# A change to a kernel

A Trainium2 kernel in Tile. Each change is traced through the code before it is run; then its result is given, and at the end why.

## The inputs

From the reference program:

~~~python
D_MODEL = 1024
BATCH = 1
SEQ = 1024
DEPTH = 1
DEC_BATCH = 8
DEC_SEQ = 8
PAST_LEN = 8192
PAGE_SIZE = 128
SSD_EXPAND = 2
SSD_WIDTH = SSD_EXPAND * D_MODEL
SSD_HEAD_DIM = 64
SSD_HEADS = SSD_WIDTH // SSD_HEAD_DIM
SSD_GROUPS = 8
SSD_HEADS_PER_GROUP = SSD_HEADS // SSD_GROUPS
SSD_STATE = 128
SSD_CONV = 4
SSD_CHUNK = 128
SSD_CONV_DIM = SSD_WIDTH + 2 * SSD_GROUPS * SSD_STATE
S5_WIDTH = D_MODEL
S5_GROUP_SIZE = 16
S5_GROUPS = S5_WIDTH // S5_GROUP_SIZE
S5_STATE = 64
DT_MIN = 0.001
DT_MAX = 0.1
NORM_EPS = 1e-6
PROJ_SIZES = (SSD_WIDTH, SSD_CONV_DIM, SSD_HEADS, S5_WIDTH, S5_WIDTH, D_MODEL, D_MODEL)
PROJ_DIM = sum(PROJ_SIZES)
kernel_name = 'hybrid_ssd_s5_gated_decode_step'
_first_inputs = setup_inputs
_narrow_inputs = setup_inputs
~~~

The reference program's inputs, by name, type and shape:

~~~text
x_prompt: float32 [1, 1024, 1024]
x_sample: float32 [8, 8, 1024]
state_conv: float32 [1, 8, 3, 4096]
state_ssm: float32 [1, 8, 32, 64, 128]
state_s5_re: float32 [1, 8, 64, 64]
state_s5_im: float32 [1, 8, 64, 64]
norm_w: float32 [1, 1024]
w_in: float32 [1, 1024, 10272]
conv_w: float32 [1, 4, 4096]
conv_b: float32 [1, 4096]
dt_bias: float32 [1, 32]
A_log: float32 [1, 32]
D_ssd: float32 [1, 32]
ssd_norm_w: float32 [1, 2048]
w_down_ssd: float32 [1, 2048, 1024]
lam_re: float32 [1, 64, 64]
lam_im: float32 [1, 64, 64]
log_dt: float32 [1, 64]
B_re: float32 [1, 64, 64, 16]
B_im: float32 [1, 64, 64, 16]
C_re: float32 [1, 64, 16, 64]
C_im: float32 [1, 64, 16, 64]
D_s5: float32 [1, 1024]
w_glu: float32 [1, 1024, 1024]
b_glu: float32 [1, 1024]
w_down_s5: float32 [1, 1024, 1024]
w_out: float32 [1, 1024, 1024]
final_norm_w: float32 [1024]
~~~

## The kernel

This version passes the check below. Parts that the changes do not touch are left out, as marked.

~~~python
import math
from contextlib import ExitStack
import numpy as np
import concourse.bacc as bacc
import concourse.bass as bass
import concourse.tile as tile
from concourse import mybir
from concourse.bass_utils import run_bass_kernel_spmd
F32 = mybir.dt.float32
F32R = mybir.dt.float32r
I32 = mybir.dt.int32
AF = mybir.ActivationFunctionType
ALU = mybir.AluOpType
MUL, ADD, SUB, MAX, MIN = ALU.mult, ALU.add, ALU.subtract, ALU.max, ALU.min
P = 128
TOK = 1088
BLOCKS = ((0, 512), (512, 288), (800, 288))
HALF, QTR = 544, 272
LAG = 4
RATE_S5, RATE_SSD = 1.45, 1.5
WARM = 14
EPS = 1e-6
NOSYNC = mybir.DependencyInfo(mybir.DependencyClass.NoSync, mybir.DependencyReason.DATA)
NEG = -1e30
W_GLU, W_DS5, W_DSSD, W_OUT = 80, 88, 96, 112
C_ID, C_TRI, C_NEG, C_STRI, C_SNEG, C_SBLK, C_SB8, C_EYE, C_ONE, C_R4 = 0, 128, 256, 384, 448, 512, 576, 584, 600, 728
NCONST = 732
K_NW, K_CW, K_CB, K_SNW, K_BG, K_DS, K_D5, K_DTB, K_AL, K_FW = 0, 8, 136, 168, 184, 192, 208, 216, 248, 280
NPACK = 288
class Ordered:
    def __init__(self, tc, engine):
        self.tc, self.engine, self.last = tc, engine, None
    def __getattr__(self, name):
        f = getattr(self.engine, name)
        def call(*args, **kw):
            ins = f(*args, **kw).ins
            if self.last is not None:
                self.tc.add_manual_dep(ins, self.last.name, NOSYNC, reason="order")
            self.last = ins
        return call
class Kernel:
    def __init__(self, ctx, tc, a):
        self.ctx, self.tc, self.a, self.nc = ctx, tc, a, tc.nc
        self.n = 0
        self.pe = Ordered(tc, tc.nc.tensor)
        self.sync0 = Ordered(tc, tc.nc.sync)
        self.side = []
        self.credit = 0.0
    def pool(self, name, side=None, **kw):
        p = self.tc.tile_pool(name=name, bufs=1, side=side, reuse_waits="tile", **kw)
        return p
    def name(self, s):
        self.n += 1
        return f"{s}_{self.n}"
    def t(self, pool, shape, tag, bufs=1, dt=F32):
        return pool.tile(shape, dt, tag=tag, bufs=bufs, name=self.name(tag))
    def mm(self, *args, **kw):
        self.pe.matmul(*args, **kw)
    def tr(self, *args):
        self.pe.transpose(*args)
    def psum(self, tag):
        bufs = {"d": 3, "t": 2, "y": 2, "s": 1}[tag]
        return self.pp.tile([P, 512], F32, tag=tag, bufs=bufs, name=self.name("ps" + tag))
    def rsqrt_steps(self, pool, v, shape, tag, V):
        y = self.t(pool, shape, tag + "y")
        w = self.t(pool, shape, tag + "w")
        V.tensor_scalar(y.bitcast(I32), v.bitcast(I32), 1, None, op0=ALU.logical_shift_right)
        yield y
        V.tensor_scalar(y.bitcast(I32), y.bitcast(I32), -1, 0x5F3759DF, op0=MUL, op1=ADD)
        yield y
        V.tensor_scalar(v, v, -0.5, None, op0=MUL)
        yield y
        for _ in range(3):
            V.tensor_tensor(w, v, y, op=MUL)
            yield y
            V.tensor_tensor(w, w, y, op=MUL)
            yield y
            V.scalar_tensor_tensor(y, w, 1.5, y, op0=ADD, op1=MUL)
            yield y
    def rsqrt(self, pool, v, shape, tag, V=None):
        for y in self.rsqrt_steps(pool, v, shape, tag, V or self.nc.vector):
            pass
        return y
    def weights(self, idx, sync=None, S=None, V=None, width=P):
        nc = self.nc
        raw = self.t(self.wp, [P, 8, width], "raw", 2)
        hi = self.t(self.wp, [P, 8, width], "whi", 2, F32R)
        lo = self.t(self.wp, [P, 8, width], "wlo", 2, F32R)
        (sync or nc.sync).dma_start(raw, self.a["wt"][idx] if idx is not None else self.a["wdt"])
        if S is None:
            self.split((hi, lo, raw), nc.scalar, nc.vector)
        return hi, lo, raw
    @staticmethod
    def split(w, S, V):
        hi, lo, raw = w
        S.copy(hi, raw)
        V.tensor_tensor(lo, raw, hi.bitcast(F32), op=SUB)
    def dense(self, idx, xh, xl, evac, width=P, blocks=BLOCKS, w=None):
        wh, wl, _ = w or self.weights(idx, width=width)
        n = 8
        for bi, (b0, nb) in enumerate(blocks):
            ps = self.psum("d")
            for k in range(n):
                for j, (l, m) in enumerate(((wh, xh), (wl, xh), (wh, xl))):
                    self.mm(ps[:width, :nb], l[:, k % 8], m[k][:, b0:b0 + nb],
                            start=k == 0 and j == 0, stop=k == n - 1 and j == 2)
            evac(bi, b0, nb, ps[:width, :nb])
            yield
    def drive(self, main, rate=0.0):
        for _ in main:
            self.credit += rate
            while self.credit >= 1:
                self.credit -= 1
                self.stage()
    def stage(self):
        while self.side:
            try:
                next(self.side[0])
                return True
            except StopIteration:
                self.side.pop(0)
        return False
    def flush(self):
        while self.stage():
            pass
        self.credit = 0.0
    def cmul(self, E, tmp, shape, ore, oim, ar, ai, br, bi, tag="cm"):
        for o, x, y, op in ((ore, br, bi, SUB), (oim, bi, br, ADD)):
            t1 = self.t(tmp, shape, tag + "1")
            t2 = self.t(tmp, shape, tag + "2")
            E.tensor_tensor(t1, ar, x, op=MUL)
            E.tensor_tensor(t2, ai, y, op=MUL)
            E.tensor_tensor(o, t1, t2, op=op)
    def setup(self):
        nc, ctx = self.nc, self.ctx
        self.cp = ctx.enter_context(self.pool("const", side="left"))
        self.wp = ctx.enter_context(self.pool("weights", side="left"))
        self.sg = ctx.enter_context(self.pool("stage", side="left"))
        self.pp = ctx.enter_context(self.pool("psum", space=bass.MemoryType.PSUM))
        self.dp = ctx.enter_context(self.tc.tile_pool(name="dram", bufs=1, space=bass.MemoryType.DRAM))
        self.cn = self.t(self.cp, [P, NCONST], "cn")
        self.pk = self.t(self.cp, [P, NPACK], "pk")
        cn = self.cn
        self.ident = cn[:, C_ID:C_ID + P]
        self.tri = cn[:, C_TRI:C_TRI + P]
        self.neg = cn[:, C_NEG:C_NEG + P]
        self.ones = cn[:, C_ONE:C_ONE + P]
        self.d = {}
        for nm, sh in (("cs", [32, TOK]), ("yz", [16, P, TOK]), ("ssq", [8, TOK]), ("rs", [8, TOK]),
                       ("sz5", [8, P, TOK]), ("ta", [8, P, TOK]), ("tb", [8, P, TOK]), ("mb", [8, P, TOK])):
            self.d[nm] = [self.dp.tile(sh[1:], F32, tag=f"{nm}{i}", name=f"d_{nm}{i}") for i in range(sh[0])] \
                if len(sh) == 3 else self.dp.tile(sh, F32, tag=nm, name=f"d_{nm}")
    def zt(self):
        return self.t(self.sg, [P, 512], "zt", 3)
    def norm_in(self, tiles, dst):
        nc, a, pk = self.nc, self.a, self.pk
        V, S, G = Ordered(self.tc, nc.vector), Ordered(self.tc, nc.scalar), Ordered(self.tc, nc.gpsimd)
        self.hh = [self.t(self.hp, [P, TOK], f"hh{k}", dt=F32R) for k in range(8)]
        self.hl = [self.t(self.hp, [P, TOK], f"hl{k}", dt=F32R) for k in range(8)]
        with ExitStack() as st:
            p0 = st.enter_context(self.pool("p0", side="left"))
            sync = self.sync0
            wu = self.t(p0, [P, P], "wu")
            G.memset(wu, 0.0)
            on = self.t(p0, [P, 32], "on")
            G.memset(on, 1.0)
            acc = self.psum("s")
            for _ in range(WARM):
                self.mm(acc[:, :P], wu, wu, start=True, stop=True)
            xr = {}
            def load(h, k):
                x = xr[h, k] = self.t(p0, [P, HALF], "x", 16)
                sync.dma_start(x, a["xt"][:, k, HALF * h:HALF * h + HALF])
            def weight(idx):
                raw = self.t(self.wp, [P, 8, P], "raw", 2)
                sync.dma_start(raw, a["wt"][idx])
                return self.t(self.wp, [P, 8, P], "whi", 2, F32R), self.t(self.wp, [P, 8, P], "wlo", 2, F32R), raw
            sync.dma_start(pk, a["pk"])
            ws = [weight(tiles[0])]
            load(0, 0)
            load(0, 1)
            ws.append(weight(tiles[1]))
            for k in range(2, 8):
                load(0, k)
            sync.dma_start(self.cn, a["cn"])
            for k in range(8):
                load(1, k)
            nw = lambda k: pk[:, K_NW + k:K_NW + k + 1]
            sl = lambda h: slice(HALF * h, HALF * h + HALF)
            sq = {}
            def split(k, h, E=V):
                x, hi, lo = xr[h, k], self.hh[k][:, sl(h)], self.hl[k][:, sl(h)]
                S.activation(hi, x, AF.Copy, scale=nw(k))
                E.scalar_tensor_tensor(lo, x, nw(k), hi.bitcast(F32), op0=MUL, op1=SUB)
            def square(k, h, E):
                t = sq[h, k] = self.t(p0, [P, HALF], "sq", 8)
                if E is S:
                    S.activation(t, xr[h, k], AF.Square)
                else:
                    E.tensor_tensor(t, xr[h, k], xr[h, k], op=MUL)
            W = HALF // 4
            def add(k, h):
                for j in range(4):
                    self.mm(acc[32 * j:32 * j + 32, :W], on, sq[h, k][:, W * j:W * j + W], start=k == 0, stop=k == 7)
            bank = {}
            def product(j, h, k):
                wh, wl, _ = ws[j]
                for b in range(2):
                    if k == 0:
                        bank[j, h, b] = self.psum("tdyddtydtdyddtyd"[4 * h + 2 * (j % 2) + b])
                    c = slice(HALF * h + QTR * b, HALF * h + QTR * b + QTR)
                    for i, (l, m) in enumerate(((wh, self.hh), (wl, self.hh), (wh, self.hl))):
                        self.mm(bank[j, h, b][:, :QTR], l[:, k], m[k][:, c], start=k + i == 0, stop=k == 7 and i == 2)
            rsb = self.t(p0, [P, TOK], "rsb")
            half = {}
            def norms(h):
                v = self.t(p0, [P, W], "v", 2)
                V.tensor_scalar(v, acc[:, :W], 1.0 / 1024, EPS, op0=MUL, op1=ADD)
                yield
                for rs in self.rsqrt_steps(p0, v, [P, W], "r", V):
                    yield
                ex = half[h] = self.t(p0, [P, 4, W], "ex", 2)
                V.tensor_tensor(ex, rs.unsqueeze(1).to_broadcast([P, 4, W]),
                                self.cn[:, C_R4:C_R4 + 4].unsqueeze(2).to_broadcast([P, 4, W]), op=MUL)
            def spread(h):
                for b in range(2):
                    ps = self.psum("y")
                    self.mm(ps[:, :QTR], self.ones, half[h][:, 2 * b:2 * b + 2].rearrange("p j w -> p (j w)"), start=True, stop=True)
                    S.copy(rsb[:, HALF * h + QTR * b:HALF * h + QTR * b + QTR], ps[:, :QTR])
            def gates(h):
                todo = []
                for j in range(2):
                    for b in range(2):
                        c = slice(HALF * h + QTR * b, HALF * h + QTR * b + QTR)
                        z, th = self.t(p0, [P, QTR], "z", 4), self.t(p0, [P, QTR], "th", 4)
                        V.tensor_tensor(z, bank[j, h, b][:, :QTR], rsb[:, c], op=MUL)
                        S.activation(th, z, AF.Tanh, scale=0.5)
                        todo.append((j, c, z, th))
                        yield
                for j, c, z, th in todo:
                    V.scalar_tensor_tensor(z, th, 1.0, z, op0=ADD, op1=MUL)
                    sync.dma_start(dst[j][:, c], z)
                    yield
            def scale(k, h):
                (G if k % 2 else V).tensor_tensor(xr[h, k], xr[h, k], rsb[:, sl(h)], op=MUL)
            def finish(h):
                scale(0, h)
                for k in range(8):
                    if k < 7:
                        scale(k + 1, h)
                        yield
                    split(k, h)
                    yield
            def weight_split(j, k0, k1):
                wh, wl, raw = (x[:, k0:k1] for x in ws[j])
                S.copy(wh, raw)
                V.tensor_tensor(wl, raw, wh.bitcast(F32), op=SUB)
            def mix(*gens, n=(1, 1)):
                gens = list(gens)
                while any(gens):
                    for i, g in enumerate(gens):
                        for _ in range(n[i]):
                            if g and next(g, 1):
                                gens[i] = None
                                break
            def some(g, n):
                for _ in range(n):
                    next(g, None)
            weight_split(0, 0, 2)
            split(0, 0)
            weight_split(0, 2, 8)
            split(1, 0)
            weight_split(1, 0, 8)
            for k in range(2, 8):
                split(k, 0)
            for k in range(8):
                square(k, 0, S if k in (3, 5, 7) else G)
            for k in range(5):
                split(k, 1)
            for j, k in ((0, 0), (0, 1), (1, 0), (1, 1)):
                product(j, 0, k)
            for k in range(2, 8):
                product(0, 0, k)
                product(1, 0, k)
                if k > 3:
                    add(k - 4, 0)
            for k in range(4, 8):
                add(k, 0)
            nA = norms(0)
            some(nA, 3)
            for k in range(5, 8):
                some(nA, 2)
                split(k, 1)
            some(nA, 99)
            for k in range(8):
                square(k, 1, S if k in (3, 5, 7) else G)
            for k in range(6):
                product(0, 1, k)
            spread(0)
            for k in range(6, 8):
                product(0, 1, k)
            gA = gates(0)
            some(gA, 8)
            for k in range(8):
                add(k, 1)
            nB, fA = norms(1), finish(0)
            ws.append(weight(tiles[2]))
            weight_split(2, 0, 8)
            mix(nB, fA)
            for k in range(6):
                product(1, 1, k)
            spread(1)
            for k in range(6, 8):
                product(1, 1, k)
            ws.append(weight(tiles[3]))
            some(fA, 4)
            gB = gates(1)
            some(gB, 8)
            weight_split(3, 0, 8)
            some(fA, 99)
            for _ in finish(1):
                pass
        for h in range(2):
            for k in range(8 + LAG):
                for j, kk in ((2, k), (3, k - LAG)):
                    if 0 <= kk < 8:
                        product(j, h, kk)
                        if kk == 7:
                            for b in range(2):
                                self.silu_evac(dst[j], HALF * h + QTR * b, bank[j, h, b][:, :QTR])
                if h == 1 and k % 2:
                    yield
    def decays(self, p):
        nc, pk, cn = self.nc, self.pk, self.cn
        V, S = nc.vector, nc.scalar
        cp = self.cp
        W = 288
        keep = lambda nm, w=W: self.t(cp, [P, w], nm)
        self.dt, self.ncs, self.dec = keep("dt"), keep("ncs"), keep("dec")
        self.etot, self.etots = keep("etot", 256), keep("etots", 256)
        if True:
            dts = self.t(p, [32, 1115], "xc", 8)
            b1, b2 = (self.t(p, [P, TOK], "ysb", 2) for _ in range(2))
            yield from self.dense(None, self.hh, self.hl,
                                  lambda bi, b0, nb, ps: S.copy(dts[:, b0:b0 + nb], ps), width=32)
            yield
            ps = self.psum("t")
            for c in range(9):
                n = P if c < 8 else 64
                self.tr(ps[:n, c * 32:(c + 1) * 32], dts[:, c * P:c * P + n], self.ident[:32, :32])
            dt = self.dt
# ... lines 352 to 409 left out
    def conv_tile(self, p, idx, mt, out):
        nc = self.nc
        V, S, G = nc.vector, nc.scalar, nc.gpsimd
# ... lines 413 to 416 left out
        def evac(bi, b0, nb, ps):
            if bi < 2:
                S.copy(xp[:, 3 + b0:3 + b0 + nb], ps)
            else:
# ... lines 421 to 424 left out
                xc = self.t(p, [P, 1115], "xc", 8)
                cw = lambda j: self.cwh[:, mt * 4 + j:mt * 4 + j + 1]
                W = 1112
                S.activation(xc[:, :W], xp[:, 3:], AF.Identity, bias=self.cwh[:, 128 + mt:129 + mt], scale=cw(3))
                for j in (2, 1, 0):
                    V.scalar_tensor_tensor(xc[:, :W], xp[:, j:j + W], cw(j), xc[:, :W], op0=MUL, op1=ADD)
                S.activation(xp[:, :W], xc[:, :W], AF.Tanh)
                V.scalar_tensor_tensor(xc[:, :W], xp[:, :W], 1.0, xc[:, :W], op0=ADD, op1=MUL)
                out.append(xc)
        yield from self.dense(idx, self.hh, self.hl, evac)
    def gate_tile(self, p, idx, out):
        nc = self.nc
        sz = self.t(p, [P, TOK], "sz", 3)
        out.append(sz)
        def evac(bi, b0, nb, ps):
            th = self.zt()
            nc.scalar.activation(th[:, :nb], ps, AF.Tanh, scale=0.5)
            nc.vector.scalar_tensor_tensor(sz[:, b0:b0 + nb], th[:, :nb], 1.0, ps, op0=ADD, op1=MUL)
        yield from self.dense(idx, self.hh, self.hl, evac)
    def silu_evac(self, dst, b0, ps):
        nc, nb = self.nc, ps.shape[1]
        th = self.zt()
        nc.scalar.activation(th[:, :nb], ps, AF.Tanh, scale=0.5)
        nc.vector.scalar_tensor_tensor(th[:, :nb], th[:, :nb], 1.0, ps, op0=ADD, op1=MUL)
        nc.sync.dma_start(dst[:, b0:b0 + nb], th[:, :nb])
    def silu_out(self, idx, dst):
        yield from self.dense(idx, self.hh, self.hl, lambda bi, b0, nb, ps: self.silu_evac(dst, b0, ps))
    def tanh_out(self, idx, dst):
        nc = self.nc
        def evac(bi, b0, nb, ps):
            th = self.zt()
            nc.scalar.activation(th[:, :nb], ps, AF.Tanh, scale=0.5)
            nc.sync.dma_start(dst[:, b0:b0 + nb], th[:, :nb])
        yield from self.dense(idx, self.hh, self.hl, evac)
    def ssd(self, p, g, xcs, szs):
        nc, a = self.nc, self.a
        V, S, G = nc.vector, nc.scalar, nc.gpsimd
        x0, x1, Bc, Cc = xcs
        ys = [self.t(p, [P, TOK], "ysb", 2) for _ in range(2)]
        h4 = lambda x: x.rearrange("p (h q) -> p h q", h=4)
        s0 = self.t(p, [P, 8, 256], "s0")
        nc.sync.dma_start(s0, a["s0"][g])
        state = [None]
        chunk = {}
        def prepare(c):
            smp = c == 8
            L = 64 if smp else P
# ... lines 472 to 543 left out
        def round_(r):
            L, hc, cl, xs, ea, m, bt, xdt, xd, bx = chunk[8]
            for tag, b in (("s", 4 * r), ("t", 4 * r + 2)):
                sp = self.psum(tag)
                for j in range(2):
                    self.mm(sp[:, 256 * j:256 * j + 256], bx[:, b + j], xd[:64], start=True, stop=True)
                sv = s0[:, b:b + 2].rearrange("p b q -> p (b q)")
                V.tensor_tensor(sv, sv, sp, op=ADD)
# ... lines 552 to 567 left out
        ps = self.psum("s")
# ... lines 569 to 576 left out
    def s5_params(self, p, px):
        nc, a = self.nc, self.a
        V, S, G = nc.vector, nc.scalar, nc.gpsimd
# ... lines 580 to 612 left out
        step, _ = exp(x, 32, "ex1", False)
# ... lines 614 to 625 left out
        def reduce(x):
            n = tm("rn", 32)
            V.tensor_scalar(n, x, 1.0 / two_pi, 12582912.0, op0=MUL, op1=ADD)
            V.tensor_scalar(n, n, 12582912.0, None, op0=SUB)
            for c in (c1, c2, c3):
                V.scalar_tensor_tensor(x, n, -c, x, op0=MUL, op1=ADD)
# ... lines 632 to 636 left out
        V.tensor_scalar(h, ang, 0.5, None, op0=MUL)
        V.tensor_tensor(h2, h, h, op=MUL)
# ... lines 639 to 641 left out
        V.scalar_tensor_tensor(sn, sn, 1.0, h, op0=ADD, op1=MUL)
# ... lines 643 to 647 left out
        V.scalar_tensor_tensor(sin, cs, 1.0, sn, op0=ADD, op1=MUL)
        V.tensor_scalar(sin, sin, 2.0, None, op0=MUL)
        V.scalar_tensor_tensor(cm1, sn, -2.0, sn, op0=MUL, op1=MUL)
        V.tensor_scalar(cos, cm1, 1.0, None, op0=ADD)
        yield
        a_re, a_im = tm("a_re"), tm("a_im")
        V.tensor_tensor(a_re, mag, cos, op=MUL)
        V.tensor_tensor(a_im, mag, sin, op=MUL)
# ... lines 656 to 659 left out
        V.tensor_tensor(den, lr, lr, op=MUL)
        V.tensor_tensor(t2, li, li, op=MUL)
        V.tensor_tensor(den, den, t2, op=ADD)
# ... lines 663 to 680 left out
        for lo, n in ((1, 1), (2, 2), (4, 3)):
# ... lines 682 to 701 left out
        for lo, hi, n, o in ((1, 1, 1, 2), (1, 2, 1, 3), (2, 2, 1, 4), (1, 4, 3, 5)):
# ... lines 703 to 705 left out
    def u_tile(self, p, i):
        nc = self.nc
        S = nc.scalar
        ub = self.t(p, [P, 8, 136], "ub", 1)
        def evac(bi, b0, nb, ps):
            npr = min(nb, 1024 - b0)
            S.copy(ub[:, :, 8 + b0 // 8:8 + (b0 + npr) // 8], ps[:, :npr].rearrange("p (c j) -> p j c", j=8))
            if npr < nb:
                S.copy(ub[:, :, 0:8], ps[:, npr:].rearrange("p (c j) -> p j c", j=8))
                nc.sync.dma_start(self.ud[i].rearrange("(j k) g c -> (k g) j c", j=8), ub)
        yield from self.dense(48 + i, self.hh, self.hl, evac)
    def s5(self, p):
        nc, a = self.nc, self.a
        V, S, G = nc.vector, nc.scalar, nc.gpsimd
        B = [dict() for _ in range(9)]
        def kernels(i):
# ... lines 722 to 724 left out
            gd = self.dp.tile([P, 240], F32, tag=f"gd{i}", name=f"d_gd{i}")
# ... lines 726 to 728 left out
            CA = self.t(p, [P, 2, 4, 9, 16], "CA", 2)
# ... lines 730 to 766 left out
        def inputs(i):
            b = B[i]
            ps4 = slice(4 * i, 4 * i + 4)
            U = b["U"] = self.t(p, [P, 8, 136], "U")
# ... lines 771 to 830 left out
        def run(g, n):
            for _ in range(n):
                next(g)
                yield
# ... lines 835 to 855 left out
    def gelu_tile(self, p, i):
        nc = self.nc
        V, S = nc.vector, nc.scalar
        yl = self.t(p, [P, 8, 136], "yl", 2)
        nc.sync.dma_start(yl, self.yd[i].rearrange("(i k) g c -> (k g) i c", i=8))
        yg = self.t(p, [P, TOK], "yg", 1)
        S.activation(yg[:, :1024].rearrange("p (c j) -> p j c", j=8), yl[:, :, 8:], AF.Gelu_apprx_tanh)
        S.activation(yg[:, 1024:].rearrange("p (c j) -> p j c", j=8), yl[:, :, :8], AF.Gelu_apprx_tanh)
        S.copy(self.yh[i], yg)
        V.tensor_tensor(self.yl[i], yg, self.yh[i].bitcast(F32), op=SUB)
    def glu(self, p, gh, gl):
        nc, pk = self.nc, self.pk
        V, S, G = nc.vector, nc.scalar, nc.gpsimd
        bh = self.t(p, [P, 8], "bh")
        V.tensor_scalar(bh, pk[:, K_BG:K_BG + 8], 0.5, None, op0=MUL)
        for m in range(8):
# ... lines 872 to 875 left out
            G.tensor_tensor(sz, sz, y, op=MUL)
            def evac(bi, b0, nb, ps):
                sl = slice(b0, b0 + nb)
                t = self.zt()[:, :nb]
                S.activation(t, ps, AF.Tanh, scale=0.5, bias=bh[:, m:m + 1])
                V.scalar_tensor_tensor(t, t, 1.0, sz[:, sl], op0=ADD, op1=MUL)
                S.activation(gh[m][:, sl], t, AF.Copy, scale=0.25)
                V.scalar_tensor_tensor(gl[m][:, sl], t, 0.25, gh[m][:, sl].bitcast(F32), op0=MUL, op1=SUB)
            yield from self.dense(W_GLU + m, self.yh, self.yl, evac)
    def down_s5(self, gh, gl):
        nc = self.nc
        for m in range(8):
            def evac(bi, b0, nb, ps):
                sl = slice(b0, b0 + nb)
                tb = self.zt()[:, :nb]
                nc.sync.dma_start(tb, self.d["tb"][m][:, sl])
                nc.vector.scalar_tensor_tensor(tb, tb, 1.0, ps, op0=ADD, op1=MUL)
                nc.sync.dma_start(self.d["mb"][m][:, sl], tb)
            yield from self.dense(W_DS5 + m, gh, gl, evac)
    def group_norms(self, p):
        nc = self.nc
        V = nc.vector
        v = self.t(p, [P, 68], "gv")
        flat = lambda d: d.rearrange("g t -> (g t)").rearrange("(p c) -> p c", c=68)
        nc.sync.dma_start(v, flat(self.d["ssq"]))
        V.tensor_scalar(v, v, 1.0 / 256, EPS, op0=MUL, op1=ADD)
        r = self.rsqrt(p, v, [P, 68], "gn")
        nc.sync.dma_start(flat(self.d["rs"]), r)
    def yn_block(self, p, t0, hs, ls):
        nc = self.nc
        V, S = nc.vector, nc.scalar
# ... lines 907 to 919 left out
    def down_ssd(self, p, t0, yn, mh, ml):
        nc = self.nc
        V, S = nc.vector, nc.scalar
# ... lines 923 to 941 left out
    def out_proj(self, p, t0, mh, ml, last):
        nc, a = self.nc, self.a
        V, S, G = nc.vector, nc.scalar, nc.gpsimd
# ... lines 945 to 947 left out
        acc = [None, None]
        W = QTR // 4
        todo = []
        def add(q, m, sq):
            if m == 0:
                acc[q] = self.psum("y")
            for j in range(4):
                self.mm(acc[q][32 * j:32 * j + 32, :W], self.ones[:, :32], sq[:, W * j:W * j + W], start=m == 0, stop=m == 7)
        def finish(q):
            v = self.t(p, [P, W], "fv", 2)
            V.tensor_scalar(v, acc[q][:, :W], 1.0 / 1024, EPS, op0=MUL, op1=ADD)
            rs = self.rsqrt(p, v, [P, W], "fr")
            ex = self.t(p, [P, 4, W], "fx")
            V.tensor_tensor(ex, rs.unsqueeze(1).to_broadcast([P, 4, W]),
                            self.cn[:, C_R4:C_R4 + 4].unsqueeze(2).to_broadcast([P, 4, W]), op=MUL)
            yield
            rp = self.psum("t")
            self.mm(rp[:, :QTR], self.ones, ex.rearrange("p j w -> p (j w)"), start=True, stop=True)
            rc = self.zt()
            S.copy(rc[:, :QTR], rp[:, :QTR])
            for i in (5, 0, 1, 2, 6, 3, 4, 7):
                fw, o = self.pk[:, K_FW + i:K_FW + i + 1], xo[q][:, i]
                if i < 5:
                    V.scalar_tensor_tensor(o, o, fw, rp[:, :QTR], op0=MUL, op1=MUL)
                else:
                    G.tensor_scalar(o, o, fw, 1.0, op0=MUL, op1=MUL)
                    G.tensor_tensor(o, o, rc[:, :QTR], op=MUL)
                nc.sync.dma_start(a["y"][:, i, t0 + QTR * q:t0 + QTR * q + QTR], o)
        ws = {}
# ... lines 977 to 979 left out
        for m, q in order:
            if m not in ws:
                ws[m] = self.weights(W_OUT + m)
            def evac(_, b0, nb, ps):
                o = xo[q][:, m]
                V.tensor_tensor(o, o, ps, op=ADD)
                sq = self.zt()
                S.activation(sq[:, :nb], o, AF.Square)
                if todo:
                    add(*todo.pop())
                todo.append((q, m, sq))
# ... lines 991 to 997 left out
        def end():
            add(*todo.pop())
            for q in (1,) if last else (0, 1):
                f = finish(q)
                next(f)
                yield
                for _ in f:
                    pass
        self.ending = end()
    def build(self):
# ... lines 1008 to 1011 left out
        self.ud = [self.dp.tile([P, 8, 136], F32, tag=f"ud{i}", name=f"d_ud{i}") for i in range(8)]
        self.yd = [self.dp.tile([P, 8, 136], F32, tag=f"yd{i}", name=f"d_yd{i}") for i in range(8)]
        p = left.enter_context(self.pool("s5", side="left"))
        start = self.norm_in([56, 57, 58, 59], self.d["sz5"])
        next(start)
        with ExitStack() as sx:
            self.side = [self.s5_params(p, sx.enter_context(self.pool("s5x", side="left")))]
            self.drive(start, 2.0)
            self.flush()
        py = left.enter_context(self.pool("s5y", side="left"))
        for i in range(8):
            if i == 1:
                self.side = [self.s5(py)]
            self.drive(self.u_tile(py, i), RATE_S5)
        for m in range(4, 8):
            self.drive(self.silu_out(56 + m, self.d["sz5"][m]), RATE_S5)
        for m in range(8):
            self.drive(self.tanh_out(64 + m, self.d["ta"][m]), RATE_S5)
        self.flush()
        left.close()
        self.cst = self.t(self.cp, [P, 32, 8, 3], "cst")
        nc.sync.dma_start(self.cst, a["cst"])
        self.cwh = self.t(self.cp, [P, 160], "cwh")
        nc.vector.tensor_scalar(self.cwh, self.pk[:, K_CW:K_CW + 160], 0.5, None, op0=MUL)
        p = left.enter_context(self.pool("ssd", side="left"))
        self.cso = self.t(p, [P, 32, 9, 3], "cso")
        dec = self.decays(p)
        for _ in range(3):
            next(dec)
        self.side = [dec]
        for g in range(8):
            xcs, szs = [], []
            for j in range(4):
                self.drive(self.conv_tile(p, 6 * g + j, (2 * g, 2 * g + 1, 16 + g, 24 + g)[j], xcs), RATE_SSD)
            for j in range(2):
                self.drive(self.gate_tile(p, 6 * g + 4 + j, szs), RATE_SSD)
# ... lines 1048 to 1100 left out
    same = j[:, None] // 8 == j[None, :] // 8
# ... lines 1102 to 1110 left out
_PERM = (np.arange(8)[:, None, None] * 128 + np.arange(8)[None, None, :] * 16 + np.arange(16)[None, :, None]).reshape(-1)
def _tiles(w):
    K, M = w.shape
    return w.reshape(K // P, P, M // P, P).transpose(2, 1, 0, 3)
def _pairs(v):
    r = v.reshape((32, 2) + v.shape[1:])
    return np.ascontiguousarray(r.transpose((1, 2, 0) + tuple(range(3, r.ndim))).reshape((P, 32) + v.shape[2:]))
# ... lines 1118 to 1131 left out
    wt = np.ascontiguousarray(np.concatenate([wi, glu, ds5, dss, _tiles(f(w_out)[0])]))
    wdt = np.ascontiguousarray(w[:, 6144:6176].reshape(8, P, 32).transpose(1, 0, 2))
    col = lambda v: np.asarray(v).reshape(-1, P).T
    pk = np.zeros((P, NPACK), np.float32)
# ... lines 1136 to 1153 left out
    xt = x.T.reshape(8, P, TOK).transpose(1, 0, 2)
    return {"wt": wt, "wdt": wdt, "xt": xt, "cn": _consts(), "pk": pk, "cst": cst, "s0": s0,
            "s5p": s5p, "s5b": s5b, "s5c": s5c, "s5s": s5s}
_OUTS = {"y": (P, 8, TOK), "conv": (P, 32, 9, 3), "ssm_p": (8, P, 256), "ssm_s": (8, P, 8, 256), "s5o": (P, 2, 32, 9)}
def host_out(r):
    y = np.asarray(r["y"]).transpose(2, 1, 0).reshape(TOK, 1024)
    cv = np.asarray(r["conv"]).transpose(2, 3, 1, 0).reshape(9, 3, 4096)
    sp = np.asarray(r["ssm_p"]).transpose(0, 2, 1).reshape(1, 1, 32, 64, P)
    ss = np.asarray(r["ssm_s"]).transpose(2, 0, 3, 1).reshape(1, 8, 32, 64, P)
    s5 = np.asarray(r["s5o"]).reshape(2, 64, 2, 32, 9).transpose(2, 4, 3, 0, 1).reshape(2, 9, 64, 64)
    c = np.ascontiguousarray
    return (c(y[:1024].reshape(1, 1024, 1024)), c(y[1024:].reshape(8, 8, 1024)), c(cv[:1][None]), c(sp),
            c(s5[0, 8:][None]), c(s5[1, 8:][None]), c(cv[1:][None]), c(ss), c(s5[0, :8][None]), c(s5[1, :8][None]))
def build(tc, nc, a, **kw):
    with ExitStack() as ctx:
        Kernel(ctx, tc, a).build(**kw)
def kernel(**inputs):
    arrays = {k: np.ascontiguousarray(v) for k, v in host_in(**inputs).items()}
    nc = bacc.Bacc("TRN2", target_bir_lowering=False, num_devices=1)
    a = {k: nc.dram_tensor(k, v.shape, mybir.dt.from_np(v.dtype), kind="ExternalInput").ap() for k, v in arrays.items()}
    for k, s in _OUTS.items():
        a[k] = nc.dram_tensor(k, s, F32, kind="ExternalOutput").ap()
    with tile.TileContext(nc) as tc:
        build(tc, nc, a)
    r = run_bass_kernel_spmd(nc, [arrays], core_ids=[0])
    return host_out(r.results[0])
~~~

## The check

Each version is built for the chip and then run in the instruction-level simulator with its race detector on. The run must end, and the outputs must be finite and agree with the reference within bounds. A version can fail by a data race, a semaphore race, a deadlock, NaN or inf, wrong values, a read of memory that it has not written, or a refusal by the build. The simulator fills memory that was never written with NaN and refuses most reads of bytes that still belong to an earlier tile. Tile gives a tile its slot at its first write; tiles of one tag take their slots in the order in which the code first writes them, while other ready work may be reordered; a deadlock over slots is found when the kernel is built. The race detector takes semaphore waits and drains, with what follows from them, as order. Queue order serves between TensorE's matmuls and transposes, except in the row-tile case below; on another engine it does not order a compute instruction's write after an earlier compute instruction's read, whatever the distance. It also counts as data races, when nothing orders them, two engines on one PSUM bank and 32-partition quadrant, reads included; two matmuls from different row tiles of one tiling mode into one bank and quadrant; and two Pool instructions in which different Q7 cores both read or both write the same 16 partitions, the cores being counted from each operand's start partition. A wait on an engine's compute instruction covers its earlier compute instructions. Most reads of SBUF or PSUM bytes last written under another tensor's name are refused, padding included.

## Change 1, to the kernel above

~~~diff
--- before.py
+++ after.py
@@ -16,9 +16,9 @@
 TOK = 1088
 BLOCKS = ((0, 512), (512, 288), (800, 288))
 HALF, QTR = 544, 272
-LAG = 4
+RAW = 4
 RATE_S5, RATE_SSD = 1.45, 1.5
-WARM = 14
+WARM = 8
 EPS = 1e-6
 NOSYNC = mybir.DependencyInfo(mybir.DependencyClass.NoSync, mybir.DependencyReason.DATA)
 NEG = -1e30
@@ -155,181 +155,188 @@
     def norm_in(self, tiles, dst):
         nc, a, pk = self.nc, self.a, self.pk
         V, S, G = Ordered(self.tc, nc.vector), Ordered(self.tc, nc.scalar), Ordered(self.tc, nc.gpsimd)
+        sync = self.sync0
         self.hh = [self.t(self.hp, [P, TOK], f"hh{k}", dt=F32R) for k in range(8)]
         self.hl = [self.t(self.hp, [P, TOK], f"hl{k}", dt=F32R) for k in range(8)]
+        ws, bank, raw = {}, {}, {}
+        W = HALF // 4
+        nw = lambda k: pk[:, K_NW + k:K_NW + k + 1]
+        sl = lambda h: slice(HALF * h, HALF * h + HALF)
+        part = lambda h, b: slice(HALF * h + QTR * b, HALF * h + QTR * b + QTR)
+        def weight(j, cuts=(0, 8)):
+            ws[j] = [self.t(self.wp, [P, 8, P], tag, 2, dt) for tag, dt in (("whi", F32R), ("wlo", F32R), ("raw", F32))]
+            for k in zip(cuts, cuts[1:]):
+                sync.dma_start(ws[j][2][:, slice(*k)], a["wt"][tiles[j]][:, slice(*k)])
+                yield
+        def weight_split(j, k0, k1):
+            wh, wl, wr = (x[:, k0:k1] for x in ws[j])
+            S.copy(wh, wr)
+            V.tensor_tensor(wl, wr, wh.bitcast(F32), op=SUB)
+        def product(j, h, k):
+            wh, wl, _ = ws[j]
+            for b in range(2):
+                if k == 0:
+                    bank[j, h, b] = self.psum("tdyddtyd"[4 * h + 2 * (j % 2) + b])
+                for i, (l, m) in enumerate(((wh, self.hh), (wl, self.hh), (wh, self.hl))):
+                    self.mm(bank[j, h, b][:, :QTR], l[:, k], m[k][:, part(h, b)], start=k + i == 0, stop=k == 7 and i == 2)
+        def pair(j, h, lag):
+            for k in range(8 + lag):
+                if k < 8:
+                    product(j, h, k)
+                if k >= lag:
+                    product(j + 1, h, k - lag)
+                for jj, kk in ((j, k), (j + 1, k - lag)):
+                    if kk == 7:
+                        for b in range(2):
+                            ps = bank[jj, h, b][:, :QTR]
+                            if jj < RAW:
+                                raw[jj, h, b] = self.t(p0, [P, QTR], "z", 12)
+                                S.copy(raw[jj, h, b], ps)
+                            else:
+                                self.silu_evac(dst[jj], HALF * h + QTR * b, ps)
+                yield
+        def some(g, n):
+            for _ in range(n):
+                next(g, None)
         with ExitStack() as st:
             p0 = st.enter_context(self.pool("p0", side="left"))
-            sync = self.sync0
             wu = self.t(p0, [P, P], "wu")
             G.memset(wu, 0.0)
             on = self.t(p0, [P, 32], "on")
             G.memset(on, 1.0)
-            acc = self.psum("s")
+            acc = [self.psum("s"), None]
             for _ in range(WARM):
-                self.mm(acc[:, :P], wu, wu, start=True, stop=True)
-            xr = {}
+                self.mm(acc[0][:, :P], wu, wu, start=True, stop=True)
+            xr, sq, half = {}, {}, {}
+            rsb = self.t(p0, [P, TOK], "rsb")
             def load(h, k):
-                x = xr[h, k] = self.t(p0, [P, HALF], "x", 16)
-                sync.dma_start(x, a["xt"][:, k, HALF * h:HALF * h + HALF])
-            def weight(idx):
-                raw = self.t(self.wp, [P, 8, P], "raw", 2)
-                sync.dma_start(raw, a["wt"][idx])
-                return self.t(self.wp, [P, 8, P], "whi", 2, F32R), self.t(self.wp, [P, 8, P], "wlo", 2, F32R), raw
-            sync.dma_start(pk, a["pk"])
-            ws = [weight(tiles[0])]
-            load(0, 0)
-            load(0, 1)
-            ws.append(weight(tiles[1]))
-            for k in range(2, 8):
-                load(0, k)
-            sync.dma_start(self.cn, a["cn"])
-            for k in range(8):
-                load(1, k)
-            nw = lambda k: pk[:, K_NW + k:K_NW + k + 1]
-            sl = lambda h: slice(HALF * h, HALF * h + HALF)
-            sq = {}
-            def split(k, h, E=V):
-                x, hi, lo = xr[h, k], self.hh[k][:, sl(h)], self.hl[k][:, sl(h)]
-                S.activation(hi, x, AF.Copy, scale=nw(k))
-                E.scalar_tensor_tensor(lo, x, nw(k), hi.bitcast(F32), op0=MUL, op1=SUB)
+                xr[h, k] = self.t(p0, [P, HALF], "x", 16)
+                sync.dma_start(xr[h, k], a["xt"][:, k, sl(h)])
+            def split_hi(k, h):
+                S.activation(self.hh[k][:, sl(h)], xr[h, k], AF.Copy, scale=nw(k))
+            def split_lo(k, h):
+                V.scalar_tensor_tensor(self.hl[k][:, sl(h)], xr[h, k], nw(k), self.hh[k][:, sl(h)].bitcast(F32), op0=MUL, op1=SUB)
             def square(k, h, E):
-                t = sq[h, k] = self.t(p0, [P, HALF], "sq", 8)
+                t = sq[h, k] = self.t(p0, [P, HALF], "sq", 6)
                 if E is S:
                     S.activation(t, xr[h, k], AF.Square)
                 else:
                     E.tensor_tensor(t, xr[h, k], xr[h, k], op=MUL)
-            W = HALF // 4
             def add(k, h):
+                if k == 0 and h:
+                    acc[h] = self.psum("s")
                 for j in range(4):
-                    self.mm(acc[32 * j:32 * j + 32, :W], on, sq[h, k][:, W * j:W * j + W], start=k == 0, stop=k == 7)
-            bank = {}
-            def product(j, h, k):
-                wh, wl, _ = ws[j]
-                for b in range(2):
-                    if k == 0:
-                        bank[j, h, b] = self.psum("tdyddtydtdyddtyd"[4 * h + 2 * (j % 2) + b])
-                    c = slice(HALF * h + QTR * b, HALF * h + QTR * b + QTR)
-                    for i, (l, m) in enumerate(((wh, self.hh), (wl, self.hh), (wh, self.hl))):
-                        self.mm(bank[j, h, b][:, :QTR], l[:, k], m[k][:, c], start=k + i == 0, stop=k == 7 and i == 2)
-            rsb = self.t(p0, [P, TOK], "rsb")
-            half = {}
+                    self.mm(acc[h][32 * j:32 * j + 32, :W], on, sq[h, k][:, W * j:W * j + W], start=k == 0, stop=k == 7)
             def norms(h):
                 v = self.t(p0, [P, W], "v", 2)
-                V.tensor_scalar(v, acc[:, :W], 1.0 / 1024, EPS, op0=MUL, op1=ADD)
-                yield
-                for rs in self.rsqrt_steps(p0, v, [P, W], "r", V):
+                V.tensor_scalar(v, acc[h][:, :W], 1.0 / 1024, EPS, op0=MUL, op1=ADD)
+                rs = self.rsqrt(p0, v, [P, W], "r", V)
+                half[h] = self.t(p0, [P, 4, W], "ex", 2)
+                V.tensor_tensor(half[h], rs.unsqueeze(1).to_broadcast([P, 4, W]),
+                                self.cn[:, C_R4:C_R4 + 4].unsqueeze(2).to_broadcast([P, 4, W]), op=MUL)
+            def spread(h, b):
+                ps = self.psum("s")
+                self.mm(ps[:, :QTR], self.ones, half[h][:, 2 * b:2 * b + 2].rearrange("p j w -> p (j w)"), start=True, stop=True)
+                S.copy(rsb[:, part(h, b)], ps[:, :QTR])
+            def gates(h, js):
+                for j in js:
+                    for b in range(2):
+                        z, th = raw[j, h, b], self.t(p0, [P, QTR], "th", 2)
+                        G.tensor_tensor(z, z, rsb[:, part(h, b)], op=MUL)
+                        S.activation(th, z, AF.Tanh, scale=0.5)
+                        V.scalar_tensor_tensor(z, th, 1.0, z, op0=ADD, op1=MUL)
+                        sync.dma_start(dst[j][:, part(h, b)], z)
+            def finish(h):
+                def scale(k):
+                    (G if k % 2 else V).tensor_tensor(xr[h, k], xr[h, k], rsb[:, sl(h)], op=MUL)
+                scale(0)
+                scale(1)
+                for k in range(8):
+                    if k < 6:
+                        scale(k + 2)
+                    split_hi(k, h)
+                    split_lo(k, h)
                     yield
-                ex = half[h] = self.t(p0, [P, 4, W], "ex", 2)
-                V.tensor_tensor(ex, rs.unsqueeze(1).to_broadcast([P, 4, W]),
-                                self.cn[:, C_R4:C_R4 + 4].unsqueeze(2).to_broadcast([P, 4, W]), op=MUL)
-            def spread(h):
-                for b in range(2):
-                    ps = self.psum("y")
-                    self.mm(ps[:, :QTR], self.ones, half[h][:, 2 * b:2 * b + 2].rearrange("p j w -> p (j w)"), start=True, stop=True)
-                    S.copy(rsb[:, HALF * h + QTR * b:HALF * h + QTR * b + QTR], ps[:, :QTR])
-            def gates(h):
-                todo = []
-                for j in range(2):
-                    for b in range(2):
-                        c = slice(HALF * h + QTR * b, HALF * h + QTR * b + QTR)
-                        z, th = self.t(p0, [P, QTR], "z", 4), self.t(p0, [P, QTR], "th", 4)
-                        V.tensor_tensor(z, bank[j, h, b][:, :QTR], rsb[:, c], op=MUL)
-                        S.activation(th, z, AF.Tanh, scale=0.5)
-                        todo.append((j, c, z, th))
-                        yield
-                for j, c, z, th in todo:
-                    V.scalar_tensor_tensor(z, th, 1.0, z, op0=ADD, op1=MUL)
-                    sync.dma_start(dst[j][:, c], z)
-                    yield
-            def scale(k, h):
-                (G if k % 2 else V).tensor_tensor(xr[h, k], xr[h, k], rsb[:, sl(h)], op=MUL)
-            def finish(h):
-                scale(0, h)
-                for k in range(8):
-                    if k < 7:
-                        scale(k + 1, h)
-                        yield
-                    split(k, h)
-                    yield
-            def weight_split(j, k0, k1):
-                wh, wl, raw = (x[:, k0:k1] for x in ws[j])
-                S.copy(wh, raw)
-                V.tensor_tensor(wl, raw, wh.bitcast(F32), op=SUB)
-            def mix(*gens, n=(1, 1)):
-                gens = list(gens)
-                while any(gens):
-                    for i, g in enumerate(gens):
-                        for _ in range(n[i]):
-                            if g and next(g, 1):
-                                gens[i] = None
-                                break
-            def some(g, n):
-                for _ in range(n):
-                    next(g, None)
+            w0 = weight(0, (0, 2, 8))
+            sync.dma_start(pk[:, :8], a["pk"][:, :8])
+            next(w0)
+            load(0, 0)
+            next(w0)
+            load(0, 1)
+            some(weight(1), 1)
+            for k in range(2, 8):
+                load(0, k)
+            sync.dma_start(self.cn, a["cn"])
+            sync.dma_start(pk[:, 8:], a["pk"][:, 8:])
+            for k in range(8):
+                load(1, k)
             weight_split(0, 0, 2)
-            split(0, 0)
+            split_hi(0, 0)
+            split_lo(0, 0)
             weight_split(0, 2, 8)
-            split(1, 0)
+            split_hi(1, 0)
+            split_lo(1, 0)
             weight_split(1, 0, 8)
             for k in range(2, 8):
-                split(k, 0)
+                split_hi(k, 0)
+                split_lo(k, 0)
             for k in range(8):
                 square(k, 0, S if k in (3, 5, 7) else G)
-            for k in range(5):
-                split(k, 1)
-            for j, k in ((0, 0), (0, 1), (1, 0), (1, 1)):
-                product(j, 0, k)
-            for k in range(2, 8):
-                product(0, 0, k)
-                product(1, 0, k)
-                if k > 3:
-                    add(k - 4, 0)
-            for k in range(4, 8):
-                add(k, 0)
-            nA = norms(0)
-            some(nA, 3)
-            for k in range(5, 8):
-                some(nA, 2)
-                split(k, 1)
-            some(nA, 99)
             for k in range(8):
-                square(k, 1, S if k in (3, 5, 7) else G)
-            for k in range(6):
-                product(0, 1, k)
-            spread(0)
-            for k in range(6, 8):
-                product(0, 1, k)
-            gA = gates(0)
-            some(gA, 8)
+                split_hi(k, 1)
+                split_lo(k, 1)
             for k in range(8):
-                add(k, 1)
-            nB, fA = norms(1), finish(0)
-            ws.append(weight(tiles[2]))
+                square(k, 1, S if k > 4 else G)
+            A = pair(0, 0, 2)
+            some(A, 4)
+            for k in range(8):
+                some(A, 1)
+                if k > 1:
+                    add(k - 2, 0)
+            some(A, 9)
+            add(6, 0)
+            add(7, 0)
+            norms(0)
+            some(weight(2), 1)
+            some(weight(3), 1)
+            A = pair(0, 1, 2)
+            for k in range(10):
+                some(A, 1)
+                if k in (4, 5):
+                    spread(0, k - 4)
+                if k >= 6:
+                    add(2 * k - 12, 1)
+                    add(2 * k - 11, 1)
+            some(A, 9)
+            norms(1)
             weight_split(2, 0, 8)
-            mix(nB, fA)
-            for k in range(6):
-                product(1, 1, k)
-            spread(1)
-            for k in range(6, 8):
-                product(1, 1, k)
-            ws.append(weight(tiles[3]))
-            some(fA, 4)
-            gB = gates(1)
-            some(gB, 8)
+            A = pair(2, 0, 4)
+            gates(0, (0, 1))
+            some(A, 1)
             weight_split(3, 0, 8)
-            some(fA, 99)
+            for k in range(1, 12):
+                some(A, 1)
+                if k in (5, 6):
+                    spread(1, k - 5)
+            some(A, 9)
+            gates(1, (0, 1))
+            gates(0, (2, 3))
+            fA = finish(0)
+            A = pair(2, 1, 4)
+            for k in range(12):
+                some(A, 1)
+                some(fA, 1)
+            some(A, 9)
+            some(weight(4), 1)
+            some(weight(5), 1)
+            weight_split(4, 0, 8)
+            gates(1, (2, 3))
+            weight_split(5, 0, 8)
             for _ in finish(1):
                 pass
+        yield
         for h in range(2):
-            for k in range(8 + LAG):
-                for j, kk in ((2, k), (3, k - LAG)):
-                    if 0 <= kk < 8:
-                        product(j, h, kk)
-                        if kk == 7:
-                            for b in range(2):
-                                self.silu_evac(dst[j], HALF * h + QTR * b, bank[j, h, b][:, :QTR])
-                if h == 1 and k % 2:
-                    yield
+            yield from pair(4, h, 4)
     def decays(self, p):
         nc, pk, cn = self.nc, self.pk, self.cn
         V, S = nc.vector, nc.scalar
@@ -441,12 +448,12 @@
             nc.scalar.activation(th[:, :nb], ps, AF.Tanh, scale=0.5)
             nc.vector.scalar_tensor_tensor(sz[:, b0:b0 + nb], th[:, :nb], 1.0, ps, op0=ADD, op1=MUL)
         yield from self.dense(idx, self.hh, self.hl, evac)
-    def silu_evac(self, dst, b0, ps):
+    def silu_evac(self, dst, b0, ps, sync=None):
         nc, nb = self.nc, ps.shape[1]
         th = self.zt()
         nc.scalar.activation(th[:, :nb], ps, AF.Tanh, scale=0.5)
         nc.vector.scalar_tensor_tensor(th[:, :nb], th[:, :nb], 1.0, ps, op0=ADD, op1=MUL)
-        nc.sync.dma_start(dst[:, b0:b0 + nb], th[:, :nb])
+        (sync or nc.sync).dma_start(dst[:, b0:b0 + nb], th[:, :nb])
     def silu_out(self, idx, dst):
         yield from self.dense(idx, self.hh, self.hl, lambda bi, b0, nb, ps: self.silu_evac(dst, b0, ps))
     def tanh_out(self, idx, dst):
@@ -1012,19 +1019,19 @@
         self.ud = [self.dp.tile([P, 8, 136], F32, tag=f"ud{i}", name=f"d_ud{i}") for i in range(8)]
         self.yd = [self.dp.tile([P, 8, 136], F32, tag=f"yd{i}", name=f"d_yd{i}") for i in range(8)]
         p = left.enter_context(self.pool("s5", side="left"))
-        start = self.norm_in([56, 57, 58, 59], self.d["sz5"])
+        start = self.norm_in([56 + m for m in range(6)], self.d["sz5"])
         next(start)
         with ExitStack() as sx:
             self.side = [self.s5_params(p, sx.enter_context(self.pool("s5x", side="left")))]
-            self.drive(start, 2.0)
+            self.drive(start, 0.5)
+            for m in range(6, 8):
+                self.drive(self.silu_out(56 + m, self.d["sz5"][m]), 1.0)
             self.flush()
         py = left.enter_context(self.pool("s5y", side="left"))
         for i in range(8):
             if i == 1:
                 self.side = [self.s5(py)]
             self.drive(self.u_tile(py, i), RATE_S5)
-        for m in range(4, 8):
-            self.drive(self.silu_out(56 + m, self.d["sz5"][m]), RATE_S5)
         for m in range(8):
             self.drive(self.tanh_out(64 + m, self.d["ta"][m]), RATE_S5)
         self.flush()
~~~

### Trace

1. Hunks in diff order.
 - Constants: `LAG` becomes `RAW = 4`; `WARM` goes from 14 to 8.
 - `norm_in` helpers: `weight` is now a generator with cuts. `product` takes PSUM tags from `"tdyddtyd"`. `pair` adds evacuation into `raw[...]`, tag "z" with 12 slots, by `S.copy`. Tag "sq" drops from 8 to 6 slots and "th" from 4 to 2. `spread` uses PSUM tag "s" and `acc` becomes a two-entry list.
 - `norm_in` schedule: `pk` loads in two pieces, all 16 squares come before the first product, and the code runs pairs (0,1), (2,3), then (4,5).
 - `silu_evac` gains an optional `sync`.
 - `build`: six tiles go through `norm_in`, tiles 6 and 7 through `silu_out` beside `s5_params`, with rates 0.5 and 1.0.

2. `LAG` removal. Printed uses of `LAG` were in the old tail loop only, and that is deleted. `raw` tiles use `self.t(p0, ...)` inside `pair`, which is defined before `p0` is bound. The closure is only run later, inside the `with` for `jj < 4`. After the `with`, `pair(4, h, 4)` has jj 4 and 5, so it goes to `silu_evac` and never touches `p0`. Closed.

3. Loads. `w0 = weight(0, (0, 2, 8))` yields after each of two DMAs, and `next(w0)` is called twice. `some(weight(1), 1)` runs one DMA of 0:8. `pk[:, :8]` holds K_NW 0..7, all that `nw(k)` reads; columns 8: follow. `cn` is loaded before `norms` and `spread`. Every byte has a writer under its own name.

4. Weight slots. whi and wlo have two slots each. `weight_split(2, ...)` first writes whi2 after all of `pair(0, 1, 2)`, so whi0 has its last reader already in code. `weight_split(3, ...)` comes after one trip of `pair(2, 0, 4)`, which is `product(2, 0, 0)` and does not need tile 3. With lag 4, tile 3 is first read on trip 4. Tiles 4 and 5 follow `pair(2, 1, 4)`. Closed by code order.

5. Product banks. Tags: d 3, t 2, y 2, s 1. For h=0, j=0 takes t, d and j=1 takes y, d. For h=1, j=0 takes d, t and j=1 takes y, d. Taken in order, the d tiles are (0,0,1), (1,0,1), (0,1,0), (1,1,1). The fourth d tile needs one of the first three released, which is done by `S.copy(raw[jj, h, b], ps)`. That instruction matters in step 8.

6. The "s" slot. acc[0] lives until `norms(0)` reads it. Then `spread(0, 0)` and `spread(0, 1)` each take "s" and free it through `S.copy(rsb[:, part(h, b)], ps[:, :QTR])`. Then `add(0, 1)` takes it as acc[1]. So the first write of acc[1] waits on both spread copies on Scalar. In plain code order this is sound.

7. The "sq" slots: do six suffice when the code writes sixteen squares before any add? Number the tiles 0..7 for h=0 and 8..15 for h=1. Each is released by its own `add(k, h)`, four matmuls.
 - Tiles 0..5 take the six slots.
 - Tile 6 (Pool) needs `add(0, 0)`. PE reaches it after trips 0..6 of `pair(0, 0, 2)`: products (0,0,0..6) and (1,0,0..4), using the initially free banks t, d, y, d. Their splits precede the squares on Scalar. It can run.
 - Tile 7 (Scalar, k=7) needs `add(1, 0)`, behind trip 7. That trip's evacuation copy is on Scalar, but no later PE instruction up to `add(1, 0)` needs it. It can run.
 - Tiles 8..12 (Pool) need `add(2, 0)` to `add(6, 0)`, and tile 13 (Scalar, k=5) needs `add(7, 0)`. Trips 8 and 9 reuse open banks only. All can run.
 - Tile 14 is `square(6, 1, S)`. By now tiles 8..13 hold all six slots. One must be released, and only an `add(., 1)` releases it. The earliest is `add(0, 1)`.

8. Can `add(0, 1)` run before `square(6, 1, S)`? The PE wrapper is `Ordered`, and every call adds an edge to the previous one through `add_manual_dep(ins, self.last.name, NOSYNC, ...)`. `add(0, 1)` is emitted at k=6 of the second pair's loop, after trips 0..6 of `pair(0, 1, 2)` and after both `spread(0, ...)`.
 - Trip 2 contains `product(1, 1, 0)`, which takes the fourth d tile. It waits for `S.copy` of raw[0,0,1] or raw[1,0,1].
 - Separately, `spread(0, 1)` needs "s" freed by the `S.copy` into rsb of `spread(0, 0)`, and acc[1] needs the second such copy.
 
 `S` is also `Ordered`. In code, `square(k, 1, S if k > 4 else G)` for k=5,6,7 stands before `A = pair(0, 0, 2)`, so every evacuation copy and every rsb copy stands behind `square(6, 1)` and `square(7, 1)` on Scalar.

9. Is there a way round? Another engine doing the evacuation would break the chain, but both `pair` and `spread` name `S`. Reordering Scalar work is barred by the explicit edges. An early slot release is not available, since tiles 8..13 are each still read by their add. The cycle is: square(6,1) waits for a "sq" slot, then add(0,1), then PE order, then product(1,1,0), then a "d" bank, then S.copy of raw, then Scalar order, then square(6,1). It closes again through the single "s" bank. The old code had eight slots and emitted the h=1 squares after `add(7, 0)`, so the eight h=1 squares fitted in the slots that the h=0 adds free.

10. A correction to a possible miscount in step 8: with lag 2, trip k runs `product(1, 1, k - 2)`, so `product(1, 1, 0)` is on trip 2, well before trip 6. The cycle stands.

11. Remaining places. "z": the first twelve tiles are the pairs (0,0), (0,1) and (2,0). `pair(2, 1, 4)` needs more, and `gates(0, (0, 1))`, `gates(1, (0, 1))` and `gates(0, (2, 3))` precede it. "th" with two slots is consumed immediately. In `gates`, Pool multiplies SBUF z by SBUF rsb, which is legal since no PSUM operand is involved. Space changes in p0: z +8704 bytes, sq -4352, th -2176, a small growth; the total cannot be formed. `s5_params` is partly left out, and nothing rests on it.

12. Weighing. The slot cycle is fixed by counts and explicit order edges, so it holds on every schedule. It would be met when Tile allocates slots, before any simulation. No build refusal of another kind shows. The forecast is that the build finds a deadlock over "sq" slots at the fifteenth square.

Verdict before the run: it deadlocks (chance of passing: 3 in 100).

### Result

The version deadlocked.

~~~text
DeadlockException: Deadlock detected!
Tile psd_82_481 (needed by I-482, InstMatmult from kernel.py::36) is waiting for a slot of tag 'd' of pool 'psum' (bufs=3); all of that tag's slots are held by psd_62_295, psd_64_315, psd_79_457.
Tile sq_59_287 (needed by I-288, InstActivation from kernel.py::36) is waiting for a slot of tag 'sq' of pool 'p0' (bufs=6); all of that tag's slots are held by sq_53_275, sq_54_277, sq_55_279, sq_56_281, sq_57_283, sq_58_285.
If the tiles on a line above must be live at the same time, raise bufs= for their tag or give some of them another tag.
  line 1183, in kernel: with tile.TileContext(nc) as tc:
~~~

## Trying a fix

Steps 7 to 9 found it: `sq_59_287` is `square(6, 1, S)`, refused all six "sq" slots, and `psd_82_481` is the fourth d tile, `product(1, 1, 0)`. The last two squares must follow `add(0, 1)` and `add(1, 1)` in code; that keeps the six slots.

~~~diff
--- before.py
+++ after.py
@@ -286,5 +286,5 @@
                 split_hi(k, 1)
                 split_lo(k, 1)
-            for k in range(8):
+            for k in range(6):
                 square(k, 1, S if k > 4 else G)
             A = pair(0, 0, 2)
@@ -308,4 +308,7 @@
                     add(2 * k - 12, 1)
                     add(2 * k - 11, 1)
+                if k == 6:
+                    square(6, 1, S)
+                    square(7, 1, S)
             some(A, 9)
             norms(1)
~~~

The first fourteen squares need only the eight h=0 adds, which PE reaches without another bank. The raw and rsb copies then precede squares 6 and 7 on Scalar, whose slots come from `add(0, 1)` and `add(1, 1)`; their own adds follow at k=9. No tile is enlarged. The remaining risks are the larger "z" space, whose total is not printed, and a fault in left-out `s5_params`. Both weigh less than the closed cycle. Chance of passing: 85 in 100.

The patched version passed the check.

The patched version passed in the simulator and was not run on a chip. The patch cures the fault for the check. The try's "must follow `add(0, 1)` and `add(1, 1)` in code" is too strong: on Scalar, squares 6 and 7 need only stand behind the h=0 raw copies and the two `spread(0, ...)` copies, for which `add(0, 1)` waits through PE order. Another place to mend, not tried, is their engine, `G`. Given up is the early place of two squares; the two hunks were not tested apart.

## Why change 1 failed

The rule is that a tile past its tag's slot count must not wait on an engine with explicit order edges whose later work the releasing reader needs. It comes from slots that free only after their readers, joined to the explicit order edges of the two `Ordered` wrappers. The original kernel was protected by eight "sq" slots: each h=1 square then waits only for an h=0 add.

On a chip. The build stops while the instructions are being ordered, so no program exists and nothing reaches a chip.

The trace in hindsight. The forecast was right. Steps 7 to 9 decided it and hold. The failing message bears out the ring through the "d" tag. It does not name the second closing through the single "s" bank in steps 6 and 9, which comes later on TensorE. The failing build left the "z", "th" and weight-slot checks of steps 4 and 11 open; the patched version leaves those lines as they were, and its pass shows no fault there. The trace named no second fault, and none appeared.

To carry over. When a change cuts a tag's slots or moves its writers ahead of the readers that release them, on engines with explicit order edges, number the tiles and, for each one past the slot count, follow its releasing reader back through the engines' order for a ring. Here the first such tile, number 6, was safe and number 14 was not.
